# A change to a kernel

A Trainium2 kernel in Tile for eight cores. Each change is traced through the code before it is run; then its result is given, and at the end why.

## The inputs

From the reference program:

~~~python
D_MODEL = 1024
BATCH = 1
SEQ = 256
DEPTH = 1
ATT_HEAD_DIM = 128
ATT_HEADS = 8
ATT_WIDTH = ATT_HEADS * ATT_HEAD_DIM
MOBA_BLOCK = 256
MOBA_TOPK = 3
MOBA_QCHUNK = 64
REL_BUCKETS = 32
REL_MAX_DIST = 2048
MLSTM_HEADS = 4
MLSTM_WIDTH = D_MODEL
MLSTM_HEAD_DIM = MLSTM_WIDTH // MLSTM_HEADS
MLSTM_CHUNK = 64
QKV_BLOCK = 4
CONV_WIDTH = 4
MIX_WIDTH = ATT_WIDTH + MLSTM_WIDTH
IN_COLS = 4 * ATT_WIDTH + 2 * MLSTM_WIDTH
RMS_EPS = 1e-6
LN_EPS = 1e-5
kernel_name = "hymba_moba_mlstm_sandwich"
_first_inputs = setup_float32
_narrow_inputs = setup_float32
~~~

The reference program's inputs, by name, type and shape, before any split over the cores:

~~~text
x: bfloat16 [1, 256, 1024]
rel_bias: bfloat16 [32, 8]
g_pre: bfloat16 [1, 1024]
g_post: bfloat16 [1, 1024]
w_in: bfloat16 [1, 1024, 6144]
conv_w: bfloat16 [1, 4, 1024]
conv_b: bfloat16 [1, 1024]
wq_m: bfloat16 [1, 256, 4, 4]
wk_m: bfloat16 [1, 256, 4, 4]
wv_m: bfloat16 [1, 256, 4, 4]
w_if: bfloat16 [1, 3072, 8]
b_if: bfloat16 [1, 8]
mh_norm: bfloat16 [1, 1024]
skip: bfloat16 [1, 1024]
w_out: bfloat16 [1, 2048, 1024]
~~~

## The kernel

This version passes the check below.

~~~python
import math
import ml_dtypes
import numpy as np
from concourse import bass, mybir
F32 = mybir.dt.float32
BF = mybir.dt.bfloat16
ALU = mybir.AluOpType
ACT = mybir.ActivationFunctionType
AX = mybir.AxisListType
G = [list(range(8))]
NEG = -1.0e30
def input_shard_spec():
    eight = ("core_a", "core_b", "hbm")
    four = ("core_a", "core_b")
    return {
        "rel_bias": (None, eight),
        "g_post": (None, eight),
        "conv_w": (None, None, four),
        "conv_b": (None, four),
        "wq_m": (None, four, None, None),
        "wk_m": (None, four, None, None),
        "wv_m": (None, four, None, None),
        "mh_norm": (None, eight),
        "skip": (None, eight),
        "w_out": (None, None, eight),
    }
def _bucket(n):
    if n < 16:
        return n
    v = np.float32(math.log(2048 / 16))
    large = 16 + int(np.float32(np.log(np.float32(n) / np.float32(16))) / v * np.float32(16))
    return min(large, 31)
def _const_main():
    p = np.arange(128)
    ident = np.eye(128)
    J = np.eye(128)[::-1]
    U = (p[:, None] <= p[None, :]).astype(np.float64)
    ones = np.ones((128, 128))
    bd = (p[:, None] // 4 == np.arange(32)[None, :]).astype(np.float64)
    return np.concatenate([ident, J, U, ones, U, bd], axis=1).astype(ml_dtypes.bfloat16)
def _const_rows():
    rep = [(np.arange(64)[:, None] == 32 * b + (np.arange(128) // 4)[None, :]).astype(np.float64) for b in range(2)]
    oh = np.zeros((64, 384))
    for u in range(384):
        if u <= 255:
            oh[_bucket(255 - u), u] = 1.0
        else:
            oh[32, u] = 1.0
    return np.concatenate(rep + [oh], axis=1).astype(ml_dtypes.bfloat16)
def _const_sel():
    t = np.zeros((8, 128, 2))
    for c in range(8):
        t[c, :, c % 2] = 1.0
    return t.astype(ml_dtypes.bfloat16)
def kernel(tc, ins, outs):
    nc = tc.nc
    out = outs[0]
    cm_d = nc.inline_tensor(_const_main(), name="cmain")
    cr_d = nc.inline_tensor(_const_rows(), name="crows")
    cs_d = nc.inline_tensor(_const_sel(), name="csel")
    wdr = nc.dram_tensor("wdr", [1, 384], BF)
    V, S, T, P, Q = nc.vector, nc.scalar, nc.tensor, nc.gpsimd, nc.sync
    ET = mybir.EngineType
    BSET = "natural_log_exp_and_others"
    with (tc.sbuf_pool(name="sb", bufs=1) as sb, tc.psum_pool(name="ps", bufs=1) as ps,
          tc.manual_schedule(engines={ET.PE, ET.Activation, ET.DVE, ET.Pool, ET.SP})):
        def st(shape, dt=BF, name=None):
            return sb.tile(shape, dt, name=name)
        def pt(name, bank, dt=F32):
            return ps.tile([128, 512 if dt == F32 else 1024], dt, name=name, tag=f"bank{bank}")
        x = st([128, 2, 1024], name="x")
        cm = st([128, 672], name="cm")
        ident = st([128, 128], name="ident")
        rows = st([16, 128], name="rows")
        cbc = st([128, 2], name="cbc")
        skc = st([128, 1], name="skc")
        wqkv = st([128, 3, 2, 4], name="wqkv")
        cr = st([64, 640], name="cr")
        relw = st([33, 1], name="relw")
        bif = st([128, 8], name="bif")
        mh = st([128, 128], name="mh")
        gp = st([128, 128], name="gp")
        wxm = [st([128, 4, 256], name=f"wxm{a}") for a in range(2)]
        wifr = st([64, 3, 32], name="wifr")
        sel = st([128, 2], name="sel")
        wo = [st([128, 8, 128], name=f"wo{a}") for a in range(2)]
        hk = st([128, 256], name="hk")
        rg = st([128, 8, 4], F32, name="rg")
        ya_all = st([128, 8, 256], name="ya_all")
        ym_all = [st([128, 8, 128], name=f"ym_all{i}") for i in range(2)]
        fin = [st([128, 8, 128], name=f"fin{i}") for i in range(2)]
        fss = [st([128, 8, 1], F32, name=f"fss{i}") for i in range(2)]
        sgt = st([128, 8, 2, 2], F32, name="sgt")
        ya = st([128, 256], name="ya")
        ym = [st([128, 128], name=f"ym{i}") for i in range(2)]
        yo = [st([128, 128], name=f"yo{i}") for i in range(2)]
        yss = [st([128, 1], F32, name=f"yss{i}") for i in range(2)]
        epsr = st([128, 1], F32, name="epsr")
        lneps = st([128, 1], F32, name="lneps")
        mhalf = st([128, 2], F32, name="mhalf")
        zeros = st([128, 128], F32, name="zeros")
        c25 = st([128, 1], F32, name="c25")
        c80 = st([128, 1], F32, name="c80")
        onef = st([1, 1], F32, name="onef")
        xm = st([128, 2, 260], name="xm")
        vt = st([128, 2, 257], name="vt")
        warm = st([128, 256], name="warm")
        id0 = st([128, 128], name="id0")
        J, U, U1, U1U, bd = (
            cm[:, 128:256], cm[:, 256:384], cm[:, 256:512], cm[:, 256:640], cm[:, 640:672])
        onesb = cm[:, 384:512]
        wj = {n: st([128, 8, 128], name="wj_" + n) for n in "zgqkv"}
        xs = ins["x"][0].rearrange("(a p) d -> p a d", p=128)
        Q.dma_start(out=x[:, 0, :], in_=xs[:, 0, :])
        P.dma_start(out=x[:, 1, :], in_=xs[:, 1, :])
        S.dma_start(out=rows[0:8, :], in_=ins["g_pre"][0].rearrange("(k c) -> k c", c=128))
        S.dma_start(out=rows[8:16, :], in_=ins["conv_w"][0].rearrange("j (b c) -> (j b) c", c=128))
        S.preload_act_table(ACT.Silu)
        V.memset(warm[:], 0.0)
        V.memset(relw[:], NEG)
        V.memset(id0[:], 1.0)
        V.memset(epsr[:], 1e-6)
        V.memset(lneps[:], math.log(1e-5))
        V.memset(mhalf[:], -0.5)
        V.memset(c25[:], 25.0)
        V.memset(c80[:], 80.0)
        V.memset(zeros[:], 0.0)
        V.memset(onef[:], 1.0)
        V.memset(xm[:, :, 0:3], 0.0)
        V.memset(vt[:, :, 256:257], 1.0)
        P.dma_start(out=cr[:], in_=cr_d[:, :])
        def load_qkv(a):
            P.dma_start(out=wqkv[:, a, :, :],
                        in_=ins[("wq_m", "wk_m", "wv_m")[a]][0].rearrange("(b n) i o -> (n i) b o", b=2))
        load_qkv(0)
        load_qkv(1)
        P.affine_select(out=ident[:], in_=id0[:], pattern=[[1, 128]], base=0, channel_multiplier=-1,
                        compare_op=ALU.is_equal, fill=0.0)
        Q.dma_start(out=relw[0:32, :], in_=ins["rel_bias"][:, :])
        pid = Q.partition_id()
        win = ins["w_in"][0].rearrange("(kt p) c -> p kt c", p=128)
        for a in range(2):
            Q.dma_start(out=wxm[a][:], in_=win[:, 4 * a:4 * a + 4, bass.ds(4096 + (pid // 2) * 256, 256)])
        def load_w(n, j, lo=0, hi=8):
            Q.dma_start(out=wj[n][:, lo:hi, :], in_=win[:, lo:hi, bass.ds(1024 * j + pid * 128, 128)])
        load_w("z", 5)
        wif_d = ins["w_if"][0].rearrange("(a h m o) g -> m a h (o g)", a=3, h=4, m=64)
        Q.dma_start(out=wifr[:], in_=wif_d[:, :, bass.ds(pid // 2, 1), :].rearrange("m a h w -> m (a h) w"))
        load_w("q", 0)
        with tc.collective(replica_groups=G, shared_outs=[rg[:], ya_all[:], ym_all[0][:], ym_all[1][:], fin[0][:],
                                                          fin[1][:], fss[0][:], fss[1][:]], sems=8) as cc:
            def bcast(dst, src, k, **kw):
                inc = cc.remote_dma_broadcast_einops(dst[:], src, remote_sem=cc.sems[k], **kw)
                return lambda: cc.wait_inc(cc.sems[k], inc, acquire=[dst[:]])
            pwarm = pt("pwarm", 0)
            def dummy(n, w=256):
                for _ in range(n):
                    T.matmul(pwarm[:, 0:w], lhsT=warm[:, 0:128], rhs=warm[:, 0:w], start=True, stop=True)
            dummy(15)
            pcols = pt("pcols", 5, BF)
            T.transpose(pcols[:, 0:16], rows[:], ident[0:16, 0:16])
            pw = pt("pw", 3)
            T.matmul(pw[0:1, 0:384], lhsT=relw[:], rhs=cr[0:33, 256:640], start=True, stop=True)
            dummy(3)
            cols = st([128, 16], F32, name="cols")
            ss = st([128, 4], F32, name="ss")
            junk = st([128, 2, 512], name="junk")
            junk2 = st([128, 2, 512], name="junk2")
            r = st([128, 2], F32, name="r")
            dr = st([128, 2, 128], name="dr")
            sst = st([128, 2], F32, name="sst")
            for i in range(2):
                S.activation(junk[:, i, :], x[:, i, 0:512], ACT.Square, scale=1.0 / 32, accum_out=ss[:, 2 * i:2 * i + 1])
                V.scalar_tensor_tensor(junk2[:, i, :], x[:, i, 512:1024], 1.0 / 1024, x[:, i, 512:1024],
                                       op0=ALU.mult, op1=ALU.mult, accum_out=ss[:, 2 * i + 1:2 * i + 2])
                V.scalar_tensor_tensor(sst[:, i:i + 1], ss[:, 2 * i:2 * i + 1], 1e-6, ss[:, 2 * i + 1:2 * i + 2],
                                       op0=ALU.add, op1=ALU.add)
                P.tensor_tensor(r[:, i:i + 1], sst[:, i:i + 1], mhalf[:, 0:1], op=ALU.pow)
            V.tensor_copy(cols[:], pcols[:, 0:16])
            wrow = st([1, 384], name="wrow")
            S.copy(wrow[:], pw[0:1, 0:384])
            Q.dma_start(out=wdr[:, :], in_=wrow[:])
            Q.dma_start(out=sel[:], in_=cs_d[bass.ds(pid, 1), :, :].rearrange("c p s -> p (c s)"))
            Q.dma_start(out=cbc[:], in_=ins["conv_b"][0].rearrange("(b c) -> c b", c=128))
            Q.dma_start(out=bif[:], in_=ins["b_if"][0:1, :].to_broadcast([128, 8]))
            Q.dma_start(out=cm[:], in_=cm_d[:, :])
            load_w("k", 1)
            for a in range(2):
                load_w("v", 2, 4 * a, 4 * a + 4)
            Q.dma_start(out=hk[:], in_=bass.AP(wdr[:, :].tensor, 0, [[1, 128], [1, 256]]))
            hT = st([128, 8, 256], name="hT")
            hp = [[pt("hA0", 1), pt("hB0", 2)], [pt("hA1", 4), pt("hB1", 6), pt("hC1", 7)]]
            place = [{k: (k // 4, k % 4) for k in range(8)},
                     {k: (0, k) if k < 4 else ((k - 2) // 2, k % 2) for k in range(8)}]
            for i in range(2):
                V.tensor_scalar(dr[:, i, :], ident[:], r[:, i:i + 1], None, op0=ALU.mult)
                for k in range(8):
                    b_, c_ = place[i][k]
                    T.matmul(hp[i][b_][:, c_ * 128:(c_ + 1) * 128], lhsT=x[:, i, k * 128:(k + 1) * 128],
                             rhs=dr[:, i, :], start=True, stop=True)
            for i in range(2):
                V.tensor_tensor(hT[:, 0:4, i * 128:(i + 1) * 128], hp[i][0][:].rearrange("p (k t) -> p k t", k=4),
                                cols[:, 0:4].unsqueeze(2).to_broadcast([128, 4, 128]), op=ALU.mult)
                for k in (4, 5, 6, 7) if i == 0 else (4, 5):
                    b_, c_ = place[i][k]
                    S.activation(hT[:, k, i * 128:(i + 1) * 128], hp[i][b_][:, c_ * 128:(c_ + 1) * 128], ACT.Copy,
                                 scale=cols[:, k:k + 1])
            V.tensor_tensor(hT[:, 6:8, 128:256], hp[1][2][:, 0:256].rearrange("p (k t) -> p k t", k=2),
                            cols[:, 6:8].unsqueeze(2).to_broadcast([128, 2, 128]), op=ALU.mult)
            load_qkv(2)
            cdiag = st([128, 8, 128], name="cdiag")
            for b in range(2):
                P.tensor_tensor(
                    cdiag[:, 4 * b:4 * b + 4, :], ident[:].unsqueeze(1).to_broadcast([128, 4, 128]),
                    cols[:, 8 + b:16:2].unsqueeze(2).to_broadcast([128, 4, 128]), op=ALU.mult)
            P.dma_start(out=skc[:], in_=ins["skip"][0].rearrange("(b c) -> c b", c=128))
            pxm = [pt("pxm0", 3), pt("pxm1", 1)]
            for i in range(2):
                for b in range(2):
                    for k in range(8):
                        T.matmul(pxm[b][:, i * 128:(i + 1) * 128], lhsT=wxm[k // 4][:, k % 4, b * 128:(b + 1) * 128],
                                 rhs=hT[:, k, i * 128:(i + 1) * 128], start=(k == 0), stop=(k == 7))
            V.tensor_copy(xm[:, 0, 3:259], pxm[0][:, 0:256])
            S.copy(xm[:, 1, 3:259], pxm[1][:, 0:256])
            wqs = st([128, 3, 2, 4], F32, name="wqs")
            V.tensor_scalar(wqs[:], wqkv[:], 0.5, None, op0=ALU.mult)
            psm = pt("psm", 5)
            for b in range(2):
                T.matmul(psm[:, b * 96:(b + 1) * 96], lhsT=cr[0:64, b * 128:(b + 1) * 128],
                         rhs=wifr[:].rearrange("n a w -> n (a w)"), start=True, stop=True)
            nws = st([128, 2], F32, name="nws")
            nwb = st([128, 2], name="nwb")
            V.tensor_reduce(nws[:], wqkv[:, 2, :, :], AX.X, ALU.add)
            V.tensor_scalar(nwb[:], nws[:], -1.0 / 256, None, op0=ALU.mult)
            def proj(n, p_, lo=0, hi=8):
                for k in range(lo, hi):
                    T.matmul(p_[:, 0:256], lhsT=wj[n][:, k, :], rhs=hT[:, k, :], start=(k == 0), stop=(k == 7))
                return p_
            pz = pt("pz", 6)
            proj("z", pz, 0, 4)
            wfq = st([128, 2, 8, 2, 4], F32, name="wfq")
            wfv = st([128, 2, 8, 4], F32, name="wfv")
            for a in range(3):
                V.tensor_tensor(
                    wfq[:, :, :, a, :] if a < 2 else wfv[:],
                    psm[:, 0:192].rearrange("p (b a o g) -> p a b g o", b=2, a=3, o=4)[:, a],
                    wqs[:, a, :, :].unsqueeze(2).to_broadcast([128, 2, 8, 4]), op=ALU.mult)
            wgb = st([128, 2, 2, 8], F32, name="wg")
            wgbb = st([128, 2, 2, 8], name="wgb")
            V.tensor_reduce(wgb[:, 0, :, :].rearrange("p b g -> p (b g)"),
                            wfq[:].rearrange("p b g a o -> p (b g) (a o)"), AX.X, ALU.add)
            V.tensor_reduce(wgb[:, 1, :, :].rearrange("p b g -> p (b g)"), wfv[:].rearrange("p b g o -> p (b g) o"),
                            AX.X, ALU.add)
            V.tensor_copy(wgbb[:], wgb[:])
            bias8 = st([128, 8], F32, name="bias8")
            V.tensor_scalar(bias8[:], bif[:], 0.125, None, op0=ALU.mult)
            pcv = [pt("pcv0", 2), pt("pcv1", 4)]
            for b in range(2):
                for j in range(4):
                    T.matmul(pcv[b][:, 0:256], lhsT=cdiag[:, 4 * b + j, :], rhs=xm[:, b, j:j + 256],
                             start=(j == 0), stop=(j == 3))
            xc = st([128, 2, 256], name="xc")
            for b in range(2):
                S.activation(xc[:, b, :], pcv[b][:, 0:256], ACT.Silu, bias=cbc[:, b:b + 1])
            ws = st([128, 2, 4], name="ws")
            wbd = st([128, 8, 32, 4], name="wbd")
            V.tensor_scalar(ws[:], wqkv[:, 1, :, :], 1.0 / 16, None, op0=ALU.mult)
            mk = st([128, 128], F32, name="mk")
            V.tensor_scalar(mk[:], U, -300.0, 300.0, op0=ALU.mult, op1=ALU.add)
            def bdiag(e, k, src):
                e.tensor_tensor(wbd[:, k, :, :], bd.unsqueeze(2).to_broadcast([128, 32, 4]),
                                src.unsqueeze(1).to_broadcast([128, 32, 4]), op=ALU.mult)
            for k, src in ((0, wqkv[:, 0, 0, :]), (1, wqkv[:, 0, 1, :]), (2, ws[:, 0, :]), (3, ws[:, 1, :])):
                bdiag(V, k, src)
            W = lambda k: wbd[:, k, :, :].rearrange("p n o -> p (n o)")
            wsv = st([128, 2, 2, 4], name="wsv")
            for b in range(2):
                for hf in range(2):
                    q_ = (b + hf) % 2
                    P.tensor_tensor(wsv[:, b, hf, :], wqkv[:, 2, b, :], sel[:, q_:q_ + 1].to_broadcast([128, 4]), op=ALU.mult)
                    bdiag(P, 4 + 2 * b + hf, wsv[:, b, hf, :])
            pg = psm[:, 256:272]
            for i in range(2):
                for b in range(2):
                    T.matmul(pg[:, i * 8:(i + 1) * 8], lhsT=xm[:, b, 3 + i * 128:3 + (i + 1) * 128],
                             rhs=wgbb[:, 1, b, :], start=(i == 0 and b == 0), stop=False)
            proj("z", pz, 4, 8)
            for b in range(2):
                for i in range(2):
                    T.matmul(pg[:, i * 8:(i + 1) * 8], lhsT=xc[:, b, i * 128:(i + 1) * 128],
                             rhs=wgbb[:, 0, b, :], start=False, stop=(i == 1 and b == 1))
            for i in range(2):
                V.tensor_tensor(
                    sgt[:, :, :, i].rearrange("p (h d) f -> p h d f", d=2),
                    pg[:, i * 8:(i + 1) * 8].rearrange("p (f h) -> p h f", f=2).unsqueeze(2).to_broadcast([128, 4, 2, 2]),
                    bias8[:].rearrange("p (f h) -> p h f", f=2).unsqueeze(2).to_broadcast([128, 4, 2, 2]), op=ALU.add)
            V.memset(wj["g"][0:1, 0, 0:1], 0.0)
            wait_g = bcast(rg, sgt[:].rearrange("p s f i -> p s (f i)"), 0, rearrange="R p S f -> S p R f")
            load_w("g", 3)
            for a in range(2):
                Q.dma_start(out=wo[a][:], in_=ins["w_out"][0].rearrange("(a j k) n -> a k j n", a=2, k=128)[a])
            Q.dma_start(out=mh[:], in_=ins["mh_norm"][0:1, :].to_broadcast([128, 128]))
            Q.dma_start(out=gp[:], in_=ins["g_post"][0:1, :].to_broadcast([128, 128]))
            sz = st([128, 256], name="sz")
            S.activation(sz[:], pz[:, 0:256], ACT.Silu)
            S.preload_act_table_set(BSET)
            csk = st([128, 2], name="csk")
            dsk = st([128, 2, 128], name="dsk")
            P.tensor_tensor(csk[:], sel[:], skc[:, 0:1].to_broadcast([128, 2]), op=ALU.mult)
            for b in range(2):
                P.tensor_tensor(dsk[:, b, :], ident[:], csk[:, b:b + 1].to_broadcast([128, 128]), op=ALU.mult)
            pq, pk = pt("pqm", 3), pt("pkm", 1)
            for b in range(2):
                T.matmul(pq[:, b * 256:(b + 1) * 256], lhsT=W(b), rhs=xc[:, b, :], start=True, stop=True)
            for b in range(2):
                T.matmul(pk[:, b * 256:(b + 1) * 256], lhsT=W(2 + b), rhs=xc[:, b, :], start=True, stop=True)
            qm = st([128, 2, 256], name="qm")
            km = st([128, 2, 256], name="km")
            V.tensor_copy(qm[:].rearrange("p b t -> p (b t)"), pq[:])
            V.tensor_copy(km[:].rearrange("p b t -> p (b t)"), pk[:])
            pqa = proj("q", pt("pqa", 6))
            qa = st([128, 256], name="qa")
            ka = st([128, 256], name="ka")
            va = st([128, 2, 128], name="va")
            gmx = st([128, 256], F32, name="gmx")
            ge = st([128, 256], F32, name="ge")
            gs = st([128, 256], name="gs")
            sg = st([128, 256], name="sg")
            S.mul(qa[:], pqa[:, 0:256], 128 ** -0.5)
            pv = [pt("pv0", 7), pt("pv1", 1)]
            nvm = st([128, 2], F32, name="nvm")
            def v_mlstm(i):
                for b in range(2):
                    xi = xm[:, b, 3 + i * 128:3 + (i + 1) * 128]
                    T.matmul(pv[i][:, 0:256], lhsT=xi,
                             rhs=wbd[:, 4 + 2 * b:6 + 2 * b, :, :].rearrange("p h n o -> p (h n o)"),
                             start=(b == 0), stop=(b == 1))
                for b in range(2):
                    T.matmul(pv[i][:, 256:257], lhsT=xm[:, b, 3 + i * 128:3 + (i + 1) * 128], rhs=nwb[:, b:b + 1],
                             start=(b == 0), stop=(b == 1))
            def v_evac(i):
                S.copy(nvm[:, i:i + 1], pv[i][:, 256:257])
                S.activation(vt[:, i, 0:256], pv[i][:, 0:256], ACT.Identity, bias=nvm[:, i:i + 1])
            v_mlstm(0)
            v_mlstm(1)
            pka = pt("pka", 6)
            proj("k", pka, 0, 4)
            wait_g()
            vv = st([128, 4], F32, name="vv")
            nlf = st([128, 2], F32, name="nlf")
            an = st([128, 2], F32, name="an")
            ee = st([128, 2], F32, name="ee")
            ll = st([128, 2], F32, name="ll")
            hi = st([128, 4], name="hi")
            lo = st([128, 4], name="lo")
            M = st([128, 256], F32, name="M")
            ac = st([128, 2], F32, name="ac")
            nF = st([128, 2], F32, name="nF")
            E = st([128, 256], F32, name="E")
            D = st([128, 384], name="D")
            Wm = st([128, 384], name="Wm")
            nm = st([128, 2], F32, name="nm")
            em = st([128, 2], F32, name="em")
            V.tensor_reduce(vv[:], rg[:].rearrange("p r f -> p f r"), AX.X, ALU.add)
            V.scalar_tensor_tensor(an[:], vv[:, 2:4], -1.0, vv[:, 2:4], op0=ALU.mult, op1=ALU.min)
            S.activation(ee[:], an[:], ACT.Exp)
            S.activation(ll[:], ee[:], ACT.Ln, bias=1.0)
            v_evac(0)
            v_evac(1)
            V.tensor_copy(hi[:, 0:2], vv[:, 0:2])
            V.tensor_tensor(lo[:, 0:2], vv[:, 0:2], hi[:, 0:2], op=ALU.subtract)
            for o_ in (hi[:, 2:4], nlf[:]):
                V.scalar_tensor_tensor(o_, vv[:, 2:4], 0.0, ll[:], op0=ALU.min, op1=ALU.subtract, reverse1=True)
            V.tensor_tensor(lo[:, 2:4], nlf[:], hi[:, 2:4], op=ALU.subtract)
            pab = [pt("pab0", 4), pt("pab1", 3)]
            bc = lambda t_, c: t_[:, c:c + 1].to_broadcast([128, 128])
            for i in range(2):
                for t_ in (hi, lo):
                    T.matmul(pab[i][:, 0:128], lhsT=bc(t_, i), rhs=ident[:], start=(t_ is hi), stop=False)
            for t_ in (hi, lo):
                T.matmul(pab[0][:, 0:128], lhsT=bc(t_, 2), rhs=U, start=False, stop=(t_ is lo))
            pf = psm[:, 288:290]
            for t_ in (hi, lo):
                T.matmul(pf[:, 0:2], lhsT=U, rhs=t_[:, 2:4], start=(t_ is hi), stop=False)
            for t_ in (hi, lo):
                T.matmul(pf[:, 1:2], lhsT=onesb, rhs=t_[:, 2:3], start=False, stop=(t_ is lo))
            for t_ in (hi, lo):
                T.matmul(pab[1][:, 0:128], lhsT=bc(t_, 2), rhs=onesb, start=False, stop=False)
                T.matmul(pab[1][:, 0:128], lhsT=bc(t_, 3), rhs=U, start=False, stop=(t_ is lo))
            psc = pt("psc", 2)
            for b in range(2):
                T.matmul(psc[:, 0:256], lhsT=km[:, b, 0:128], rhs=qm[:, b, :], start=(b == 0), stop=(b == 1))
            for b in range(2):
                T.matmul(psc[:, 256:384], lhsT=km[:, b, 128:256], rhs=qm[:, b, 128:256], start=(b == 0), stop=(b == 1))
            proj("k", pka, 4, 8)
            pmc = psm[:, 304:306]
            V.tensor_tensor_scan(M[:, 0:128], pab[0][:, 0:128], zeros[:], 0.0, op0=ALU.max, op1=ALU.max)
            V.tensor_tensor(ac[:], vv[:, 0:2], pf[:, 0:2], op=ALU.add)
            V.scalar_tensor_tensor(E[:, 0:128], M[:, 0:128], ac[:, 0:1], mk[:], op0=ALU.subtract, op1=ALU.max)
            S.activation(D[:, 0:128], E[:, 0:128], ACT.Exp, scale=-1.0)
            S.copy(ka[:], pka[:, 0:256])
            V.tensor_copy(nF[:], pf[:, 0:2])
            V.tensor_tensor_scan(M[:, 128:256], pab[1][:, 0:128], zeros[:], M[:, 127:128], op0=ALU.max, op1=ALU.max)
            V.tensor_tensor(Wm[:, 0:128], psc[:, 0:128], D[:, 0:128], op=ALU.mult)
            V.scalar_tensor_tensor(E[:, 128:256], M[:, 128:256], ac[:, 1:2], mk[:], op0=ALU.subtract, op1=ALU.max)
            S.activation(D[:, 128:256], M[:, 128:256], ACT.Exp, scale=-1.0, bias=ac[:, 0:1])
            S.activation(D[:, 256:384], E[:, 128:256], ACT.Exp, scale=-1.0)
            def m_col(i):
                T.matmul(pmc[:, i:i + 1], lhsT=M[0:1, i * 128:(i + 1) * 128], rhs=onef[:], start=True, stop=True)
            def em_col(i):
                c = slice(i, i + 1)
                V.scalar_tensor_tensor(nm[:, c], pmc[:, c], nF[:, c], c25[:], op0=ALU.subtract, op1=ALU.min, reverse0=True)
                S.activation(em[:, c], nm[:, c], ACT.Exp, scale=2.0, bias=lneps[:])
            pn = [pt("pn0", 4), pt("pn1", 2)]
            pa_ = pt("pa", 6)
            pa = [pa_[:, 0:128], pa_[:, 128:384]]
            pva = pt("pva", 3)
            nmx = st([128, 2], F32, name="nmx")
            sme = st([128, 2], F32, name="sme")
            rse = st([128, 2], F32, name="rse")
            pr = st([128, 2, 256], name="pr")
            dse = st([128, 2, 128], name="dse")
            prT = st([128, 384], name="prT")
            dq = st([128, 2], F32, name="dq")
            sq = st([128, 2], F32, name="sq")
            vd = st([128, 2], F32, name="vd")
            lv = st([128, 2], F32, name="lv")
            f = st([128, 2], F32, name="f")
            jn = st([128, 256], name="jn")
            hn = st([128, 2, 128], name="hn")
            df = st([128, 2, 128], name="df")
            wait_m = [None, None]
            def skip_mm(i):
                for b in range(2):
                    T.matmul(phT[i][:, 0:128], lhsT=dsk[:, b, :], rhs=xc[:, b, i * 128:(i + 1) * 128],
                             start=(b == 0), stop=False)
            def attn_scores(i):
                n = 128 * (i + 1)
                T.matmul(pa[i], lhsT=qa[:, i * 128:(i + 1) * 128], rhs=ka[:, 0:n], start=True, stop=False)
                T.matmul(pa[i], lhsT=J, rhs=hk[:, 256 - n:256], start=False, stop=True)
            def v_proj(i):
                for k in range(8):
                    T.matmul(pva[:, i * 128:(i + 1) * 128], lhsT=hT[:, k, i * 128:(i + 1) * 128], rhs=wj["v"][:, k, :],
                             start=(k == 0), stop=(k == 7))
            def attn_max(i):
                V.tensor_reduce(nmx[:, i:i + 1], pa[i], AX.X, ALU.max, negate=True)
            def attn_exp(i):
                n = 128 * (i + 1)
                S.activation(pr[:, i, 0:n], pa[i], ACT.Exp, bias=nmx[:, i:i + 1], accum_out=sme[:, i:i + 1])
            def ln_stats(i):
                c = slice(i, i + 1)
                S.activation(dq[:, c], pn[i][:, 256:257], ACT.Square, scale=math.sqrt(1e-5))
                S.activation(jn[:], pn[i][:, 0:256], ACT.Square, scale=1.0 / 16, accum_out=sq[:, c])
            def ln_mid(i):
                c = slice(i, i + 1)
                V.scalar_tensor_tensor(vd[:, c], dq[:, c], em[:, c], sq[:, c], op0=ALU.max, op1=ALU.add)
                S.activation(lv[:, c], vd[:, c], ACT.Ln)
                S.activation(f[:, c], lv[:, c], ACT.Exp, scale=-0.5)
                V.tensor_tensor(hn[:, i, :], pn[i][:, 0:128], mh[:], op=ALU.mult)
            def ln_end(i):
                V.tensor_scalar(df[:, i, :], ident[:], f[:, i:i + 1], None, op0=ALU.mult)
                T.matmul(phT[i][:, 0:128], lhsT=hn[:, i, :], rhs=df[:, i, :], start=False, stop=True)
                V.tensor_tensor(ym[i][:], phT[i][:, 0:128], sz[:, i * 128:(i + 1) * 128], op=ALU.mult)
                wait_m[i] = bcast(ym_all[i], ym[i][:], 2 + i, repeat="R p f -> S p R f")
            phT = [pt("phT0", 1), pt("phT1", 5)]
            m_col(0)
            skip_mm(0)
            T.matmul(pn[0][:, 0:257], lhsT=Wm[:, 0:128], rhs=vt[:, 0, :], start=True, stop=True)
            attn_scores(0)
            attn_scores(1)
            m_col(1)
            pgp = pt("pgp", 0)
            proj("g", pgp, 0, 4)
            em_col(0)
            V.tensor_tensor(Wm[:, 128:384], psc[:, 128:384], D[:, 128:384], op=ALU.mult)
            em_col(1)
            ln_stats(0)
            T.matmul(pn[1][:, 0:257], lhsT=Wm[:, 128:256], rhs=vt[:, 0, :], start=True, stop=False)
            T.matmul(pn[1][:, 0:257], lhsT=Wm[:, 256:384], rhs=vt[:, 1, :], start=False, stop=True)
            proj("g", pgp, 4, 8)
            skip_mm(1)
            v_proj(0)
            ln_mid(0)
            attn_max(0)
            attn_exp(0)
            ln_stats(1)
            ln_end(0)
            attn_max(1)
            v_proj(1)
            ln_mid(1)
            S.activation(gmx[:], pgp[:, 0:256], ACT.Relu, bias=c80[:])
            attn_exp(1)
            ln_end(1)
            S.activation(ge[:], gmx[:], ACT.Exp, scale=-1.0, bias=c80[:])
            S.activation(ge[:], ge[:], ACT.Ln, bias=1.0)
            V.reciprocal(rse[:], sme[:])
            V.tensor_tensor(dse[:], ident[:].unsqueeze(1).to_broadcast([128, 2, 128]),
                            rse[:].unsqueeze(2).to_broadcast([128, 2, 128]), op=ALU.mult)
            ppt = pt("ppt", 7)
            T.matmul(ppt[:, 0:128], lhsT=pr[:, 0, 0:128], rhs=dse[:, 0, :], start=True, stop=True)
            T.matmul(ppt[:, 128:256], lhsT=pr[:, 1, 0:128], rhs=dse[:, 1, :], start=True, stop=True)
            T.matmul(ppt[:, 256:384], lhsT=pr[:, 1, 128:256], rhs=dse[:, 1, :], start=True, stop=True)
            S.activation(gs[:], ge[:], ACT.Exp, scale=-1.0)
            S.copy(va[:].rearrange("p i d -> p (i d)"), pva[:, 0:256])
            V.tensor_copy(prT[:], ppt[:, 0:384])
            V.tensor_tensor(sg[:], gs[:], pgp[:, 0:256], op=ALU.mult)
            po = pt("po", 1)
            T.matmul(po[:, 0:256], lhsT=va[:, 0, :], rhs=prT[:, 0:256], start=True, stop=False)
            T.matmul(po[:, 128:256], lhsT=va[:, 1, :], rhs=prT[:, 256:384], start=False, stop=True)
            V.tensor_tensor(ya[:], po[:, 0:256], sg[:], op=ALU.mult)
            wait_a = bcast(ya_all, ya[:], 1, repeat="R p f -> S p R f")
            pwarm = pt("pwarm2", 0)
            dummy(12)
            py = [pt("py0", 3), pt("py1", 7)]
            jk3 = st([128, 2, 128], name="jk3")
            wait_f = [None, None]
            wait_s = [None, None]
            wait_a()
            for i in range(2):
                for j in range(8):
                    T.matmul(py[i][:, 0:128], lhsT=ya_all[:, j, i * 128:(i + 1) * 128], rhs=wo[0][:, j, :],
                             start=(j == 0), stop=False)
            for i in range(2):
                wait_m[i]()
                for j in range(8):
                    T.matmul(py[i][:, 0:128], lhsT=ym_all[i][:, j, :], rhs=wo[1][:, j, :], start=False, stop=(j == 7))
                S.activation(jk3[:, i, :], py[i][:, 0:128], ACT.Square, accum_out=yss[i][:])
                wait_s[i] = bcast(fss[i], yss[i][:], 6 + i, repeat="R p f -> S p R f")
                V.tensor_tensor(yo[i][:], py[i][:, 0:128], gp[:], op=ALU.mult)
                wait_f[i] = bcast(fin[i], yo[i][:], 4 + i, repeat="R p f -> S p R f")
            s2 = st([128, 2], F32, name="s2")
            l2 = st([128, 2], F32, name="l2")
            rr = st([128, 2], F32, name="rr")
            ot = st([128, 2, 1024], name="ot")
            os_ = out[0].rearrange("(a p) d -> p a d", p=128)
            tmp = st([128, 2, 512], name="tmp")
            n3 = lambda a: a.rearrange("p (r n) -> p r n", n=128)
            def rstd(i):
                wait_s[i]()
                V.tensor_reduce(s2[:, i:i + 1], fss[i][:, :, 0], AX.X, ALU.add)
                S.activation(l2[:, i:i + 1], s2[:, i:i + 1], ACT.Ln, scale=1.0 / 1024, bias=epsr[:])
                S.activation(rr[:, i:i + 1], l2[:, i:i + 1], ACT.Exp, scale=-0.5)
            def finish(i):
                wait_f[i]()
                V.scalar_tensor_tensor(n3(ot[:, i, 0:512]), fin[i][:, 0:4, :], rr[:, i:i + 1], n3(x[:, i, 0:512]),
                                       op0=ALU.mult, op1=ALU.add)
                Q.dma_start(out=os_[:, i, 0:512], in_=ot[:, i, 0:512])
                S.activation(n3(tmp[:, i, :]), fin[i][:, 4:8, :], ACT.Copy, scale=rr[:, i:i + 1])
                if i == 0:
                    rstd(1)
                V.tensor_tensor(ot[:, i, 512:1024], tmp[:, i, :], x[:, i, 512:1024], op=ALU.add)
                Q.dma_start(out=os_[:, i, 512:1024], in_=ot[:, i, 512:1024])
            rstd(0)
            finish(0)
            finish(1)
~~~

## The check

Each version is built for the chip and then run in the instruction-level simulator with its race detector on. The run must end, and the outputs must be finite and agree with the reference within bounds. A version can fail by a data race, a semaphore race, a deadlock, NaN or inf, wrong values, a read of memory that it has not written, or a refusal by the build. The simulator fills memory that was never written with NaN and refuses most reads of bytes that still belong to an earlier tile. Tile gives a tile its slot at its first write; tiles of one tag take their slots in the order in which the code first writes them, while other ready work may be reordered; a deadlock over slots is found when the kernel is built. The race detector takes semaphore waits and drains, with what follows from them, as order. Queue order serves between TensorE's matmuls and transposes, except in the row-tile case below; on another engine it does not order a compute instruction's write after an earlier compute instruction's read, whatever the distance. It also counts as data races, when nothing orders them, two engines on one PSUM bank and 32-partition quadrant, reads included; two matmuls from different row tiles of one tiling mode into one bank and quadrant; and two Pool instructions in which different Q7 cores both read or both write the same 16 partitions, the cores being counted from each operand's start partition. A wait on an engine's compute instruction covers its earlier compute instructions. Most reads of SBUF or PSUM bytes last written under another tensor's name are refused, padding included.

## Change 1, to the kernel above

~~~diff
--- before.py
+++ after.py
@@ -86,12 +86,12 @@
         wo = [st([128, 8, 128], name=f"wo{a}") for a in range(2)]
         hk = st([128, 256], name="hk")
         rg = st([128, 8, 4], F32, name="rg")
-        ya_all = st([128, 8, 256], name="ya_all")
+        ya_all = [st([128, 8, 128], name=f"ya_all{i}") for i in range(2)]
         ym_all = [st([128, 8, 128], name=f"ym_all{i}") for i in range(2)]
         fin = [st([128, 8, 128], name=f"fin{i}") for i in range(2)]
         fss = [st([128, 8, 1], F32, name=f"fss{i}") for i in range(2)]
         sgt = st([128, 8, 2, 2], F32, name="sgt")
-        ya = st([128, 256], name="ya")
+        ya = [st([128, 128], name=f"ya{i}") for i in range(2)]
         ym = [st([128, 128], name=f"ym{i}") for i in range(2)]
         yo = [st([128, 128], name=f"yo{i}") for i in range(2)]
         yss = [st([128, 1], F32, name=f"yss{i}") for i in range(2)]
@@ -147,8 +147,8 @@
         wif_d = ins["w_if"][0].rearrange("(a h m o) g -> m a h (o g)", a=3, h=4, m=64)
         Q.dma_start(out=wifr[:], in_=wif_d[:, :, bass.ds(pid // 2, 1), :].rearrange("m a h w -> m (a h) w"))
         load_w("q", 0)
-        with tc.collective(replica_groups=G, shared_outs=[rg[:], ya_all[:], ym_all[0][:], ym_all[1][:], fin[0][:],
-                                                          fin[1][:], fss[0][:], fss[1][:]], sems=8) as cc:
+        with tc.collective(replica_groups=G, shared_outs=[rg[:], ya_all[0][:], ya_all[1][:], ym_all[0][:], ym_all[1][:], fin[0][:],
+                                                          fin[1][:], fss[0][:], fss[1][:]], sems=9) as cc:
             def bcast(dst, src, k, **kw):
                 inc = cc.remote_dma_broadcast_einops(dst[:], src, remote_sem=cc.sems[k], **kw)
                 return lambda: cc.wait_inc(cc.sems[k], inc, acquire=[dst[:]])
@@ -410,6 +410,8 @@
             def em_col(i):
                 c = slice(i, i + 1)
                 V.scalar_tensor_tensor(nm[:, c], pmc[:, c], nF[:, c], c25[:], op0=ALU.subtract, op1=ALU.min, reverse0=True)
+                if i == 0:
+                    ln_stats(0)
                 S.activation(em[:, c], nm[:, c], ACT.Exp, scale=2.0, bias=lneps[:])
             pn = [pt("pn0", 4), pt("pn1", 2)]
             pa_ = pt("pa", 6)
@@ -464,33 +466,32 @@
                 wait_m[i] = bcast(ym_all[i], ym[i][:], 2 + i, repeat="R p f -> S p R f")
             phT = [pt("phT0", 1), pt("phT1", 5)]
             m_col(0)
+            em_col(0)
             skip_mm(0)
             T.matmul(pn[0][:, 0:257], lhsT=Wm[:, 0:128], rhs=vt[:, 0, :], start=True, stop=True)
+            m_col(1)
+            V.tensor_tensor(Wm[:, 128:384], psc[:, 128:384], D[:, 128:384], op=ALU.mult)
+            em_col(1)
             attn_scores(0)
             attn_scores(1)
-            m_col(1)
             pgp = pt("pgp", 0)
-            proj("g", pgp, 0, 4)
-            em_col(0)
-            V.tensor_tensor(Wm[:, 128:384], psc[:, 128:384], D[:, 128:384], op=ALU.mult)
-            em_col(1)
-            ln_stats(0)
+            proj("g", pgp, 0, 3)
             T.matmul(pn[1][:, 0:257], lhsT=Wm[:, 128:256], rhs=vt[:, 0, :], start=True, stop=False)
             T.matmul(pn[1][:, 0:257], lhsT=Wm[:, 256:384], rhs=vt[:, 1, :], start=False, stop=True)
-            proj("g", pgp, 4, 8)
             skip_mm(1)
+            ln_mid(0)
+            ln_stats(1)
+            attn_max(0)
+            attn_max(1)
+            attn_exp(0)
+            proj("g", pgp, 3, 8)
+            ln_end(0)
+            ln_mid(1)
+            attn_exp(1)
             v_proj(0)
-            ln_mid(0)
-            attn_max(0)
-            attn_exp(0)
-            ln_stats(1)
-            ln_end(0)
-            attn_max(1)
+            ln_end(1)
             v_proj(1)
-            ln_mid(1)
             S.activation(gmx[:], pgp[:, 0:256], ACT.Relu, bias=c80[:])
-            attn_exp(1)
-            ln_end(1)
             S.activation(ge[:], gmx[:], ACT.Exp, scale=-1.0, bias=c80[:])
             S.activation(ge[:], ge[:], ACT.Ln, bias=1.0)
             V.reciprocal(rse[:], sme[:])
@@ -501,29 +502,33 @@
             T.matmul(ppt[:, 128:256], lhsT=pr[:, 1, 0:128], rhs=dse[:, 1, :], start=True, stop=True)
             T.matmul(ppt[:, 256:384], lhsT=pr[:, 1, 128:256], rhs=dse[:, 1, :], start=True, stop=True)
             S.activation(gs[:], ge[:], ACT.Exp, scale=-1.0)
-            S.copy(va[:].rearrange("p i d -> p (i d)"), pva[:, 0:256])
+            V.tensor_copy(va[:].rearrange("p i d -> p (i d)"), pva[:, 0:256])
             V.tensor_copy(prT[:], ppt[:, 0:384])
             V.tensor_tensor(sg[:], gs[:], pgp[:, 0:256], op=ALU.mult)
-            po = pt("po", 1)
-            T.matmul(po[:, 0:256], lhsT=va[:, 0, :], rhs=prT[:, 0:256], start=True, stop=False)
-            T.matmul(po[:, 128:256], lhsT=va[:, 1, :], rhs=prT[:, 256:384], start=False, stop=True)
-            V.tensor_tensor(ya[:], po[:, 0:256], sg[:], op=ALU.mult)
-            wait_a = bcast(ya_all, ya[:], 1, repeat="R p f -> S p R f")
-            pwarm = pt("pwarm2", 0)
-            dummy(12)
+            po = [pt("po0", 1), pt("po1", 6)]
+            T.matmul(po[0][:, 0:128], lhsT=va[:, 0, :], rhs=prT[:, 0:128], start=True, stop=True)
+            T.matmul(po[1][:, 0:128], lhsT=va[:, 0, :], rhs=prT[:, 128:256], start=True, stop=False)
+            T.matmul(po[1][:, 0:128], lhsT=va[:, 1, :], rhs=prT[:, 256:384], start=False, stop=True)
+            wait_a = [None, None]
+            for i in range(2):
+                V.tensor_tensor(ya[i][:], po[i][:, 0:128], sg[:, i * 128:(i + 1) * 128], op=ALU.mult)
+                wait_a[i] = bcast(ya_all[i], ya[i][:], (1, 8)[i], repeat="R p f -> S p R f")
             py = [pt("py0", 3), pt("py1", 7)]
             jk3 = st([128, 2, 128], name="jk3")
             wait_f = [None, None]
             wait_s = [None, None]
-            wait_a()
-            for i in range(2):
-                for j in range(8):
-                    T.matmul(py[i][:, 0:128], lhsT=ya_all[:, j, i * 128:(i + 1) * 128], rhs=wo[0][:, j, :],
-                             start=(j == 0), stop=False)
+            pwarm = pt("pwarm2", 0)
+            dummy(10)
             for i in range(2):
                 wait_m[i]()
                 for j in range(8):
-                    T.matmul(py[i][:, 0:128], lhsT=ym_all[i][:, j, :], rhs=wo[1][:, j, :], start=False, stop=(j == 7))
+                    T.matmul(py[i][:, 0:128], lhsT=ym_all[i][:, j, :], rhs=wo[1][:, j, :], start=(j == 0), stop=False)
+                dummy(6)
+            dummy(4)
+            for i in range(2):
+                wait_a[i]()
+                for j in range(8):
+                    T.matmul(py[i][:, 0:128], lhsT=ya_all[i][:, j, :], rhs=wo[0][:, j, :], start=False, stop=(j == 7))
                 S.activation(jk3[:, i, :], py[i][:, 0:128], ACT.Square, accum_out=yss[i][:])
                 wait_s[i] = bcast(fss[i], yss[i][:], 6 + i, repeat="R p f -> S p R f")
                 V.tensor_tensor(yo[i][:], py[i][:, 0:128], gp[:], op=ALU.mult)
~~~

### Trace

1. The hunks in order.
- Allocation: `ya_all` [128,8,256] becomes two [128,8,128] tiles. `ya` [128,256] becomes two [128,128] tiles.
- Collective: `shared_outs` lists both halves; `sems=8` becomes 9.
- `em_col`: when `i == 0` it now calls `ln_stats(0)` between the `nm` write and the `em` write.
- Issue sequence after `m_col(0)`: `em_col(0)`, `m_col(1)`, the `Wm[:, 128:384]` product and `em_col(1)` move up. The separate `ln_stats(0)` is removed. `proj("g")` splits 3+5 instead of 4+4, and the attention and norm helpers are reordered.
- Tail: the `va` copy moves from S to V. `po` becomes `po0` (bank1) and `po1` (bank6). Two broadcasts use semaphores 1 and 8. The `ym` products open the `py` groups, the `ya` products close them, and dummies are spread among them.

2. The split buffers. `ya_all[i][:, j, :]` is [128,128], with j from 0 to 7. `ya[i]` is written by `V.tensor_tensor(ya[i][:], po[i][:, 0:128], sg[:, i * 128:(i + 1) * 128]...)`. At i=0 that takes sg columns 0:128, at i=1 columns 128:256. The total number of bytes is the same as before. Shapes close.

3. Semaphore indices. Used are 0 (rg), 1 and 8 from `(1, 8)[i]`, 2 and 3 (`2 + i`), 4 and 5 (`4 + i`), 6 and 7 (`6 + i`). That is nine distinct values, 0 to 8, under `sems=9`. Each has one broadcast and one `wait_inc`, and the wait names its own destination in `acquire=[dst[:]]`. No two increments meet one wait.

4. `em_col`. Does `ln_stats` exist as a name when it is called? It is a function of the same scope, and the first call of `em_col` follows `def ln_stats`, so Python resolves it. `pn` is assigned before that call too.

What does the call read? `S.activation(dq[:, c], pn[i][:, 256:257], ACT.Square, ...)` and `S.activation(jn[:], pn[i][:, 0:256], ACT.Square, ...)`, with i=0: all 257 columns of `pn0`, tag bank4.

Who writes `pn0`? Only `T.matmul(pn[0][:, 0:257], lhsT=Wm[:, 0:128], rhs=vt[:, 0, :], start=True, stop=True)`.

5. The order of those two in the new text:
- `m_col(0)` writes `pmc[:, 0:1]`.
- `em_col(0)` issues V `nm[:, 0:1]`, then S `dq[:, 0:1]` from `pn0`, then S `jn` and `sq` from `pn0`, then S `em[:, 0:1]`.
- `skip_mm(0)` writes phT0.
- only then comes the matmul into `pn[0]`.

In the old text `ln_stats(0)` stood after that matmul. Now both reads precede the only write. Could a dependency still put the matmul first? Dependencies follow traced accesses: a read traced before any write gets no read-after-write edge, and the later matmul is the one ordered behind the read. The block is also under `manual_schedule`, which names Activation and PE, and nothing in the printed lines supplies another edge. The suspicion does not close.

6. What lies in bank 4 at that moment? Its tag passes through hA1, pcv1, pab0 and then pn0. `pab0` holds columns 0:128, last read by `V.tensor_tensor_scan(M[:, 0:128], pab[0][:, 0:128], ...)`. Columns 128:256 were last written as pcv1 (0:256), and column 256 as hA1, which filled 0:512. None of it was written under the name pn0. A tile gets its slot at its first write, so pn0 has no written byte of its own at the read. The values are stale data of other tiles. Even if finite, they would spoil `dq` and `sq`, then `vd`, `lv`, `f` and `ym0`, since no later `ln_stats(0)` repairs them.

Might it surface as a slot deadlock in the build instead? If the read had to wait for a slot that only the matmul gives, while the matmul waits behind the read, the build would report a cycle. The printed lines do not show how the builder treats a first access that is a read. The fault itself is a read before the write.

7. Remaining moves. `em_col(1)` reads `pmc[:, 1:2]` after `m_col(1)`. The `Wm` product reads psc and `D[:, 128:384]`, both written earlier. `pn1` (bank2, after psc) is first written after that product, and `ln_stats(1)` follows both pn1 matmuls. `skip_mm(1)` takes bank5 from psm after `em_col(1)` last reads `pmc`. `attn_exp(0)` follows `attn_max(0)`. `proj("g", pgp, 0, 3)` and `(3, 8)` cover k=0..7 once, with start at k=0 and stop at k=7.

8. Tail banks. `po0` takes bank1 after phT0, last read in `ln_end(0)`. `po1` takes bank6 after pa, last read in `attn_exp(1)`. py0 follows pva in bank3 after the V copy; py1 follows ppt in bank7 after `prT`. pwarm2 follows pgp in bank0 after `sg`. The `po1` pair is start then stop over the same 128 columns, as the Trainium skill asks of an accumulation group in PSUM. `V.tensor_copy` from PSUM to bf16 SBUF is a legal VectorE operand.

9. `py` groups. For each i the first `ym` product has `start=(j == 0)`, the rest accumulate, and the last `ya` product has `stop=(j == 7)`. py0 and py1 lie in different banks, and the dummies between go to bank0, so no bits are cleared. This part holds.

10. Weighing. The tail, the semaphores and the pool order trace clean. The fault that stands is `ln_stats(0)` inside `em_col(0)`, issued ahead of the only matmul that fills `pn[0]`. It does not depend on timing, since the order is fixed in the text. The forecast is a refused read of bytes in bank 4 that pn0 has never written and that belong to earlier tiles. A build-time slot cycle is the lesser alternative; wrong values would come only if the read were let through.

Verdict before the run: it reads memory that it has not written, or goes out of bounds (chance of passing: 3 in 100).

### Result

The version read memory that it had not written, or went out of bounds.

~~~text
concourse.bass_interp.WorkerFailure: Worker process crashed during simulation: 1 (exit code 1), 2 (exit code 1), 3 (exit code 1), 4 (exit code 1), 5 (exit code 1), 6 (exit code 1), 7 (exit code 1), 8 (exit code 1)
Worker 1 raised RuntimeError: Attempt to read data for psum tensor pn0_505 (id: 24) accessed memory that's potentially conflicting with
- hA1_240 (line 70, id: 6)
(The other workers' errors are in this exception's `raised`, and on stderr.)
~~~

## Trying a fix

Steps 4 to 6 found it: `pn0_505` is read by `ln_stats(0)` inside `em_col(0)` before its only matmul, and `hA1_240` is the bank 4 tile named in step 6. The call `em_col(0)` must follow that matmul; moving it keeps `ln_stats(0)` between `nm` and `em`.

~~~diff
--- before.py
+++ after.py
@@ -467,7 +467,7 @@
             phT = [pt("phT0", 1), pt("phT1", 5)]
             m_col(0)
-            em_col(0)
             skip_mm(0)
             T.matmul(pn[0][:, 0:257], lhsT=Wm[:, 0:128], rhs=vt[:, 0, :], start=True, stop=True)
+            em_col(0)
             m_col(1)
             V.tensor_tensor(Wm[:, 128:384], psc[:, 128:384], D[:, 128:384], op=ALU.mult)
~~~

The matmul writes all 257 columns of `pn[0]` before both Square activations read them, and `em_col(0)` still precedes `m_col(1)` and `ln_mid(0)`. Neither `skip_mm(0)` nor the matmul needs `nm` or `em`, so no cycle arises. `pn1` is filled before `ln_stats(1)`. What remains is a fault that the early stop hid: the ninth semaphore, the split broadcasts or the reordered `py` groups. Their banks and counts trace clean, so a pass is expected. Chance of passing: 88 in 100.

The patched version passed the check.

The run confirms the cure: the Square reads of `pn[0]` now follow the matmul that fills it, and in the code `ln_stats(0)` still stands between the `nm` and `em` writes. The patch moves one call and writes no wait; of the change it gives up only the place of `em_col(0)` above `skip_mm(0)` and the matmul. The ninth semaphore, the split broadcasts and the reordered `py` groups passed with it, none tested alone; the patched version was not run on a chip.

## Why change 1 failed

The deciding rule is the check's: most reads of SBUF or PSUM bytes last written under another tensor's name are refused, and the Square reads of `pn[0]` are among them. In the starting kernel the separate `ln_stats(0)` stood after the matmul into `pn[0]`, so both reads found the tile's own bytes.

A chip would be harmed as well (not run). By the Trainium skill's page on PSUM, unwritten bytes keep old data, so `dq` and `sq` would be computed from stale values and `ym[0]` would be wrong.

The trace in hindsight. The forecast was right, and steps 4 to 6 decided it. Step 6's open doubt about a slot cycle in the build is settled: the program was built and the simulator refused the read. Steps 2, 3 and 7 to 9 cleared the split buffers and broadcasts, the reordered helpers, the tail banks and the `py` groups; the patched version keeps those parts and passes, which agrees with them in the simulator only. Step 3's last sentence holds of broadcasts only: all eight senders add to one semaphore, and its wait counts their sum.

To carry over. When a call moves into a helper, or a helper's call moves earlier, list every tile that the moved call reads and check that the writes of the bytes it reads still stand above the new call site; in PSUM, a reused bank still holds the bytes of earlier tiles.
